# Last MLP step moved from the seven-product path to the per-chunk schedule, with a later start for the decode work

A Trainium2 kernel in Tile, reviewed for correctness before it was run.

## The reference

~~~python
import jax, jax.numpy as jnp
from jax import lax
import numpy as np
D_MODEL = 1024
BATCH = 1
SEQ = 2048
DEPTH = 1
DEC_BATCH = 8
DEC_SEQ = 4
PAST_LEN = 2048
PAGE_SIZE = 128
MIX_W = D_MODEL
M_WIDTH = MIX_W // 2
M_HEADS = 4
M_DV = M_WIDTH // M_HEADS
M_DK = M_DV // 2
QK_W = 2 * M_HEADS * M_DK
CONV_W = 4
CHUNK = 128
A_WIDTH = MIX_W - M_WIDTH
A_HEADS = 8
A_HD = A_WIDTH // A_HEADS
A_KV = 2
A_GROUP = A_HEADS // A_KV
KV_W = A_KV * A_HD
WINDOW = 128
D_FF = 4 * D_MODEL
P_DIM = 256
PROJ_W = QK_W + 2 * M_WIDTH + 2 * M_HEADS + A_WIDTH + 2 * KV_W
EPS = 1e-6
kernel_name = "hymba_mlstm_swa_sink_decode_step"
F32 = jnp.float32
def rms_norm(x, g):
    xf = x.astype(F32)
    y = xf * lax.rsqrt(jnp.mean(xf * xf, axis=-1, keepdims=True) + EPS)
    return (y * g.astype(F32)).astype(x.dtype)
def split_projection(z):
    sizes = (QK_W, M_WIDTH, M_WIDTH, 2 * M_HEADS, A_WIDTH, KV_W, KV_W)
    cuts = [int(c) for c in np.cumsum(sizes)[:-1]]
    return jnp.split(z, cuts, axis=-1)
def short_conv(u, buf, w):
    T = u.shape[1]
    up = jnp.concatenate([buf.astype(u.dtype), u], axis=1)
    out = sum(w[j] * up[:, j:j + T] for j in range(CONV_W))
    return jax.nn.silu(out), up[:, T:]
def mlstm_heads(qk, v, gates, b_gates):
    B, T, _ = qk.shape
    q, k = jnp.split(qk, 2, axis=-1)
    q = q.reshape(B, T, M_HEADS, M_DK).transpose(0, 2, 1, 3).astype(F32) * (M_DK ** -0.5)
    k = k.reshape(B, T, M_HEADS, M_DK).transpose(0, 2, 1, 3).astype(F32)
    v = v.reshape(B, T, M_HEADS, M_DV).transpose(0, 2, 1, 3).astype(F32)
    g = gates.astype(F32) + b_gates.astype(F32)
    ig = g[..., :M_HEADS].transpose(0, 2, 1)
    lf = jax.nn.log_sigmoid(g[..., M_HEADS:]).transpose(0, 2, 1)
    return q, k, v, ig, lf
def mlstm_chunk(state, blk):
    c_prev, n_prev, m_prev = state
    q, k, v, ig, lf = blk
    L = q.shape[2]
    b = jnp.cumsum(lf, axis=-1)
    causal = jnp.tril(jnp.ones((L, L), dtype=bool))
    log_d = jnp.where(causal, b[..., :, None] - b[..., None, :] + ig[..., None, :], -jnp.inf)
    log_inter = b + m_prev[..., None]
    m_t = jnp.maximum(log_inter, jnp.max(log_d, axis=-1))
    w_intra = jnp.exp(log_d - m_t[..., None])
    w_inter = jnp.exp(log_inter - m_t)
    s = jnp.einsum('bhtd,bhsd->bhts', q, k) * w_intra
    num = jnp.einsum('bhts,bhsv->bhtv', s, v) + w_inter[..., None] * jnp.einsum('bhtd,bhdv->bhtv', q, c_prev)
    den = jnp.sum(s, axis=-1) + w_inter * jnp.einsum('bhtd,bhd->bht', q, n_prev)
    h = num / jnp.maximum(jnp.abs(den), jnp.exp(-m_t))[..., None]
    b_last = b[..., -1]
    log_w = b_last[..., None] - b + ig
    m_new = jnp.maximum(b_last + m_prev, jnp.max(log_w, axis=-1))
    w_k = jnp.exp(log_w - m_new[..., None])
    decay = jnp.exp(b_last + m_prev - m_new)
    c_new = decay[..., None, None] * c_prev + jnp.einsum('bhs,bhsd,bhsv->bhdv', w_k, k, v)
    n_new = decay[..., None] * n_prev + jnp.einsum('bhs,bhsd->bhd', w_k, k)
    return (c_new, n_new, m_new), h
def mlstm_prompt(q, k, v, ig, lf):
    B, H, T, _ = q.shape
    nc = T // CHUNK
    def to_chunks(a):
        return jnp.moveaxis(a.reshape((B, H, nc, CHUNK) + a.shape[3:]), 2, 0)
    init = (jnp.zeros((B, H, M_DK, M_DV), F32), jnp.zeros((B, H, M_DK), F32), jnp.zeros((B, H), F32))
    final, h = lax.scan(mlstm_chunk, init, tuple(to_chunks(a) for a in (q, k, v, ig, lf)))
    h = jnp.moveaxis(h, 0, 2).reshape(B, H, T, M_DV)
    return final, h
def mlstm_output(h, o, g):
    B, H, T, _ = h.shape
    hn = h * lax.rsqrt(jnp.mean(h * h, axis=-1, keepdims=True) + EPS)
    hn = hn * g.astype(F32).reshape(M_HEADS, 1, M_DV)
    hn = hn.transpose(0, 2, 1, 3).reshape(B, T, M_WIDTH)
    return (jax.nn.sigmoid(o.astype(F32)) * hn).astype(o.dtype)
def alibi_slopes():
    return jnp.exp2(-8.0 * jnp.arange(1, A_HEADS + 1, dtype=F32) / A_HEADS).reshape(A_KV, A_GROUP)
def sink_softmax(scores, sinks):
    s = sinks.astype(F32).reshape(A_KV, A_GROUP)[:, :, None, None]
    m = jnp.maximum(jnp.max(scores, axis=-1, keepdims=True), s)
    e = jnp.exp(scores - m)
    return e / (jnp.sum(e, axis=-1, keepdims=True) + jnp.exp(s - m))
def swa_prompt(q, k, v, sinks):
    B, T = q.shape[:2]
    nb = T // WINDOW
    qb = q.reshape(B, nb, WINDOW, A_KV, A_GROUP, A_HD).astype(F32)
    kb = k.reshape(B, nb, WINDOW, A_KV, A_HD).astype(F32)
    vb = v.reshape(B, nb, WINDOW, A_KV, A_HD).astype(F32)
    pad = ((0, 0), (1, 0), (0, 0), (0, 0), (0, 0))
    kk = jnp.concatenate([jnp.pad(kb, pad)[:, :-1], kb], axis=2)
    vv = jnp.concatenate([jnp.pad(vb, pad)[:, :-1], vb], axis=2)
    qi = jnp.arange(WINDOW)[:, None] + WINDOW
    si = jnp.arange(2 * WINDOW)[None, :]
    d = qi - si
    band = (d >= 0) & (d <= WINDOW)
    not_first = jnp.arange(nb)[:, None, None] > 0
    valid = band[None] & (not_first | (si >= WINDOW)[None])
    scores = jnp.einsum('bnqkgd,bnskd->bnkgqs', qb, kk) * (A_HD ** -0.5)
    scores = scores - alibi_slopes()[:, :, None, None] * d.astype(F32)
    scores = jnp.where(valid[None, :, None, None], scores, -jnp.inf)
    p = sink_softmax(scores, sinks)
    out = jnp.einsum('bnkgqs,bnskd->bnqkgd', p, vv)
    return out.reshape(B, T, A_WIDTH)
def swa_sample(q, k, v, k_buf, v_buf, sinks):
    B, T = q.shape[:2]
    k_all = jnp.concatenate([k_buf.astype(k.dtype), k], axis=1)
    v_all = jnp.concatenate([v_buf.astype(v.dtype), v], axis=1)
    qi = jnp.arange(T)[:, None] + WINDOW
    si = jnp.arange(WINDOW + T)[None, :]
    d = qi - si
    valid = (d >= 0) & (d <= WINDOW)
    qh = q.reshape(B, T, A_KV, A_GROUP, A_HD).astype(F32)
    scores = jnp.einsum('bqkgd,bskd->bkgqs', qh, k_all.astype(F32)) * (A_HD ** -0.5)
    scores = scores - alibi_slopes()[:, :, None, None] * d.astype(F32)
    scores = jnp.where(valid, scores, -jnp.inf)
    p = sink_softmax(scores, sinks)
    out = jnp.einsum('bkgqs,bskd->bqkgd', p, v_all.astype(F32)).reshape(B, T, A_WIDTH)
    return out, k_all[:, T:], v_all[:, T:]
def decoder_layer(x, p, lp, state):
    B, T, _ = x.shape
    xn = rms_norm(x, lp['norm_mix_pre'])
    qk_raw, v_m, o_m, gates, q_a, k_a, v_a = split_projection(xn @ lp['w_in'])
    q_a = q_a.reshape(B, T, A_HEADS, A_HD)
    k_a = k_a.reshape(B, T, A_KV, A_HD)
    v_a = v_a.reshape(B, T, A_KV, A_HD)
    if state is None:
        conv_buf = jnp.zeros((B, CONV_W - 1, QK_W), x.dtype)
    else:
        c0, n0, m0, conv_buf, k_buf, v_buf = state
    qk, conv_new = short_conv(qk_raw, conv_buf, lp['conv_w'])
    q, k, v, ig, lf = mlstm_heads(qk, v_m, gates, lp['b_gates'])
    if state is None:
        (c_new, n_new, m_new), h = mlstm_prompt(q, k, v, ig, lf)
        att = swa_prompt(q_a, k_a, v_a, lp['attn_sinks'])
        k_new, v_new = k_a[:, -WINDOW:], v_a[:, -WINDOW:]
    else:
        init = (c0.astype(F32), n0.astype(F32), m0.astype(F32))
        (c_new, n_new, m_new), h = mlstm_chunk(init, (q, k, v, ig, lf))
        att, k_new, v_new = swa_sample(q_a, k_a, v_a, k_buf, v_buf, lp['attn_sinks'])
    y_m = mlstm_output(h, o_m, lp['mlstm_norm'])
    y_a = rms_norm(att.astype(x.dtype), lp['attn_norm'])
    mix = jnp.concatenate([y_m, y_a], axis=-1) @ lp['w_out']
    x = x + rms_norm(mix, lp['norm_mix_post'])
    u = rms_norm(x, lp['norm_ffn_pre'])
    f = jnp.square(jax.nn.relu(u @ lp['w_up'])) @ lp['w_down']
    x = x + rms_norm(f, lp['norm_ffn_post'])
    x = x + jax.nn.sigmoid(x @ lp['w_pgate']) * (p @ lp['w_pproj'])
    return x, (c_new, n_new, m_new, conv_new, k_new, v_new)
def setup_inputs(seed: int = 0) -> dict:
    key = jax.random.key(seed)
    ks = jax.random.split(key, 26)
    def nrm(k, shape, s):
        return jax.random.normal(k, shape, F32) * s
    def gain(k, width):
        return 1.0 + 0.1 * jax.random.normal(k, (DEPTH, width), F32)
    b_i = nrm(ks[0], (DEPTH, M_HEADS), 0.1)
    b_f = 3.0 + nrm(ks[1], (DEPTH, M_HEADS), 0.5)
    return {
        'x_prompt': nrm(ks[2], (BATCH, SEQ, D_MODEL), 1.0),
        'x_sample': nrm(ks[3], (DEC_BATCH, DEC_SEQ, D_MODEL), 1.0),
        'p_prompt': nrm(ks[4], (DEPTH, BATCH, SEQ, P_DIM), 1.0),
        'p_sample': nrm(ks[5], (DEPTH, DEC_BATCH, DEC_SEQ, P_DIM), 1.0),
        'state_mlstm_c': nrm(ks[6], (DEPTH, DEC_BATCH, M_HEADS, M_DK, M_DV), 0.5),
        'state_mlstm_n': nrm(ks[7], (DEPTH, DEC_BATCH, M_HEADS, M_DK), 1.0),
        'state_mlstm_m': nrm(ks[8], (DEPTH, DEC_BATCH, M_HEADS), 1.0),
        'state_mlstm_conv': nrm(ks[9], (DEPTH, DEC_BATCH, CONV_W - 1, QK_W), 1.0),
        'cache_swa_k': nrm(ks[10], (DEPTH, DEC_BATCH, WINDOW, A_KV, A_HD), 1.0),
        'cache_swa_v': nrm(ks[11], (DEPTH, DEC_BATCH, WINDOW, A_KV, A_HD), 1.0),
        'norm_mix_pre': gain(ks[12], D_MODEL),
        'w_in': nrm(ks[13], (DEPTH, D_MODEL, PROJ_W), D_MODEL ** -0.5),
        'b_gates': jnp.concatenate([b_i, b_f], axis=-1),
        'conv_w': nrm(ks[14], (DEPTH, CONV_W, QK_W), CONV_W ** -0.5),
        'mlstm_norm': gain(ks[15], M_WIDTH),
        'attn_sinks': nrm(ks[16], (DEPTH, A_HEADS), 1.0),
        'attn_norm': gain(ks[17], A_WIDTH),
        'w_out': nrm(ks[18], (DEPTH, MIX_W, D_MODEL), MIX_W ** -0.5),
        'norm_mix_post': gain(ks[19], D_MODEL),
        'norm_ffn_pre': gain(ks[20], D_MODEL),
        'w_up': nrm(ks[21], (DEPTH, D_MODEL, D_FF), D_MODEL ** -0.5),
        'w_down': nrm(ks[22], (DEPTH, D_FF, D_MODEL), D_FF ** -0.5),
        'norm_ffn_post': gain(ks[23], D_MODEL),
        'w_pgate': nrm(ks[24], (DEPTH, D_MODEL, D_MODEL), D_MODEL ** -0.5),
        'w_pproj': nrm(ks[25], (DEPTH, P_DIM, D_MODEL), P_DIM ** -0.5),
    }
def reference(x_prompt, x_sample, p_prompt, p_sample, state_mlstm_c, state_mlstm_n, state_mlstm_m,
              state_mlstm_conv, cache_swa_k, cache_swa_v, norm_mix_pre, w_in, b_gates, conv_w,
              mlstm_norm, attn_sinks, attn_norm, w_out, norm_mix_post, norm_ffn_pre, w_up, w_down,
              norm_ffn_post, w_pgate, w_pproj):
    hp, hs = x_prompt, x_sample
    new_p = [[] for _ in range(6)]
    new_s = [[] for _ in range(6)]
    for i in range(DEPTH):
        lp = {
            'norm_mix_pre': norm_mix_pre[i], 'w_in': w_in[i], 'b_gates': b_gates[i],
            'conv_w': conv_w[i], 'mlstm_norm': mlstm_norm[i], 'attn_sinks': attn_sinks[i],
            'attn_norm': attn_norm[i], 'w_out': w_out[i], 'norm_mix_post': norm_mix_post[i],
            'norm_ffn_pre': norm_ffn_pre[i], 'w_up': w_up[i], 'w_down': w_down[i],
            'norm_ffn_post': norm_ffn_post[i], 'w_pgate': w_pgate[i], 'w_pproj': w_pproj[i],
        }
        hp, sp = decoder_layer(hp, p_prompt[i], lp, None)
        st = (state_mlstm_c[i], state_mlstm_n[i], state_mlstm_m[i], state_mlstm_conv[i],
              cache_swa_k[i], cache_swa_v[i])
        hs, ss = decoder_layer(hs, p_sample[i], lp, st)
        for lst, a in zip(new_p, sp):
            lst.append(a)
        for lst, a in zip(new_s, ss):
            lst.append(a)
    c_p, n_p, m_p, conv_p, k_p, v_p = [jnp.stack(l) for l in new_p]
    c_s, n_s, m_s, conv_s, k_s, v_s = [jnp.stack(l) for l in new_s]
    return (hp, hs, c_p, n_p, m_p, conv_p, k_p, v_p, c_s, n_s, m_s, conv_s, k_s, v_s)
_drawn_inputs = setup_inputs
def setup_inputs(seed=0):
    import zlib
    import numpy as np
    out = dict(_drawn_inputs(seed))
    spreads = {}
    factors = {}
    for name, (base, spread) in spreads.items():
        noise = np.random.default_rng([zlib.crc32(name.encode()), seed]).standard_normal(out[name].shape)
        drawn = base * np.exp(spread * noise) if base else spread * noise
        out[name] = __import__('jax').numpy.asarray(drawn.astype(out[name].dtype))
    for name, factor in factors.items():
        out[name] = (out[name] * factor).astype(out[name].dtype)
    return out
~~~

## The kernel before

This version passed the check below.

Parts that the change does not touch are left out, as marked.

~~~python
from contextlib import ExitStack
import numpy as np
import concourse.bass as bass
import concourse.tile as tile
from concourse import mybir
from concourse._compat import with_exitstack
F32 = mybir.dt.float32
F32R = mybir.dt.float32r
U32 = mybir.dt.uint32
BF16 = mybir.dt.bfloat16
AF = mybir.ActivationFunctionType
ALU = mybir.AluOpType
PSUM = bass.MemoryType.PSUM
DRAM = bass.MemoryType.DRAM
P = 128
D = 1024
SEQ = 2048
NB = SEQ // P
KT = D // P
DB = 8
DT = 4
NS = DB * DT
MH = 4
MK = 64
MV = 128
AH = 8
AD = 64
WIN = 128
FF = 4096
PD = 256
EPS = 1e-6
BIG = 1e30
O_QK, O_V, O_O, O_G, O_QA, O_KA, O_VA = 0, 512, 1024, 1536, 1544, 2056, 2184
CHUNKS = ((0, 1, 2), (3, 4, 5), (6, 7, 8), (9, 10, 11), (12, 13), (14, 15))
GROUPS = (
    ((0, 1, 2), (3, 4, 5)),
    ((6, 7, 8), (9, 10, 11)),
    ((12, 13), (14, 15)),
)
CMAX = 3
HS = NS // 2
UW = CMAX * P
WT = 528
FS = 2
QB = 5
SPACE = 6.0
MPACE = 3.0
GBUF = 2
UENG = "d", "d", "ppp", "ppp", "", "p", "pp"
FAST = 2, 2, 2
TSP = 1.4
WBUF = 5
WIDE = 4
DECW = 5.0
DECF = 1.0
UPW = 7.0, 7.0
UPS = 2.8, 3.5
XTW = 2.5, 2.5
XTS = 2.8, 2.8
LBUF = 3
MIXW = 6.0
LODVE = 2
STEPS = FF // (FS * P)
STORE = 2
EMBW = 3.0
RAWS, PAIRS = 5, 7
def shape_constants():
    ident = np.eye(P, dtype=np.float32)
    s = np.arange(P)[:, None]
    t = np.arange(P)[None, :]
    mask = np.where(s <= t, 0.0, BIG).astype(np.float32)
    bt = np.arange(NS)
    ok = (bt[:, None] // DT == bt[None, :] // DT) & (bt[:, None] <= bt[None, :])
    masks = np.zeros((P, NS), np.float32)
    masks[:NS] = np.where(ok, 0.0, BIG)
    q = np.arange(P)[:, None] + WIN
    k = np.arange(2 * WIN)[None, :]
    d = q - k
    bias = np.zeros((P, 4, 2 * WIN), np.float32)
    for j in range(4):
        bias[:, j] = np.where((d >= 0) & (d <= WIN), -(2.0 ** -(j + 1)) * d, -BIG)
    row = np.arange(P)
    rg, rb, rt = row // NS, (row % NS) // DT, row % DT
    kb = np.concatenate([np.repeat(np.arange(DB), WIN), np.repeat(np.arange(DB), DT)])
    kp = np.concatenate([np.tile(np.arange(WIN), DB), WIN + np.tile(np.arange(DT), DB)])
# ... lines 86 to 114 left out
class Flow:
    def __init__(self, tc):
        self.tc, self.pe, self.t, self.sides = tc, tc.nc.tensor, 0.0, []
    def issue(self, ins, out, x, passes):
# ... lines 119 to 122 left out
        us = max(0.107, passes * n / 2400.0)
        self.t += us / 2 if out.shape[0] == 64 and passes == 4 else us
    def matmul(self, out, lhsT, rhs, start, stop):
        ins = self.pe.matmul(out, lhsT, rhs, start=start, stop=stop)
# ... lines 127 to 140 left out
    def tick(self):
        for s in self.sides:
            if s.gens and s.ready <= self.t:
                self.step(s)
    def wait(self, us):
        end = self.t + us
        while self.t < end:
# ... lines 148 to 153 left out
            self.tick()
    def drain(self, s):
        while s.gens:
            if s.ready > self.t:
# ... lines 158 to 165 left out
def hybrid_layer(ctx: ExitStack, tc: tile.TileContext, A, O):
    nc = tc.nc
    act, dve, pool = nc.scalar, nc.vector, nc.gpsimd
    pe = Flow(tc)
    swa, mls, tsp = pe.side(), pe.side(), pe.side()
    dma, put = nc.sync.dma_start, nc.gpsimd.dma_start
    here = tc.keep_in_program_order
# ... lines 173 to 184 left out
    const = ctx.enter_context(tc.tile_pool(name="const", bufs=1))
    dram = ctx.enter_context(tc.tile_pool(name="dram", bufs=1, space=DRAM))
    ps_mm = ctx.enter_context(tc.tile_pool(name="ps_mm", bufs=3, space=PSUM))
    ps_s = ctx.enter_context(tc.tile_pool(name="ps_s", bufs=2, space=PSUM))
    ps_m = ctx.enter_context(tc.tile_pool(name="ps_m", bufs=2, space=PSUM))
    ps_o = ctx.enter_context(tc.tile_pool(name="ps_o", bufs=1, space=PSUM))
    def psum(pool_, nm):
        return pool_.tile([P, 512], F32, tag="ps", name=nm)
# ... lines 193 to 195 left out
    def split_gain(hi, lo, src, g):
        n = src.shape[2]
        t = jp.tile([P, 4, P], F32, tag="g", name="g" + tname(), bufs=GBUF)[: src.shape[0], : src.shape[1], :n]
# ... lines 199 to 211 left out
    class Ring:
        def __init__(self, es, nm, raws, pairs):
            self.nm = nm
            self.raw = es.enter_context(tc.tile_pool(name=nm + "raw", bufs=raws))
            self.pair = es.enter_context(tc.tile_pool(name=nm + "pair", bufs=pairs))
            self.n = 0
            self.plan, self.ready, self.kept, self.uses, self.later = None, [], {}, {}, []
        def tile(self, n):
            self.n += 1
            t = self.pair.tile([P, 2 * WT], F32R, tag="w", name=f"{self.nm}{self.n}")
            return t[:, : 2 * n].rearrange("p (e n) -> p e n", e=2)
        def keep(self, key, t):
            self.kept[key] = dram.tile(list(t.shape), U32, name=f"{self.nm}k{len(self.kept)}")
            self.later.append((self.n, key, t))
        def store(self):
            while self.later and self.later[0][0] + STORE <= self.n:
                _, key, t = self.later.pop(0)
                here(put(self.kept[key], t.bitcast(U32)))
        def get(self, key, n, make):
            t = self.tile(n)
# ... lines 232 to 239 left out
        def load(self, n):
            return self.raw.tile([P, WT], F32, tag="r", name=f"{self.nm}r{self.n}")[:, :n]
        def product(self, key, i, src):
            def make(h, l):
                if i == 0:
                    self.blocks = []
                    for e in range(2):
                        t = self.wide.tile([P, KT // 2, 2 * P], F32, tag="w", name=f"{self.nm}b{self.n}{e}")
# ... lines 248 to 255 left out
                elif i == 3:
                    self.last = self.tile(512)
# ... lines 258 to 261 left out
                wsplit(h, l, (a11, a12, a11, a22, None, a21, a12)[i], next(eng))
            if i == 4 and key not in self.kept:
                t = self.last
                if self.uses[key] > 1:
# ... lines 266 to 315 left out
    small = ctx.enter_context(tc.tile_pool(name="small", bufs=6))
# ... lines 317 to 319 left out
    def plan():
# ... lines 321 to 338 left out
                    )
        def row(w, k, half):
            src = w[k * P : (k + 1) * P, half * 512 : half * 512 + 512]
            return (w.tensor.name, k, half), lambda key: ring.row(key, src, 512)
        def heads(k, half):
            src = w_out[512:1024, half * 512 : half * 512 + 512]
            return ("heads", k, half), lambda key: ring.heads(key, src, k, 512)
        def product(s, i):
            return ("p", s, i), lambda key: ring.product(key, i, w_up[:, s * FS * P : (s + 1) * FS * P])
        def two(s, q):
            rows = w_up[q * P : (q + 2) * P, s * FS * P : (s + 1) * FS * P].rearrange("(k p) n -> p k n", p=P)
            return ("u", s, q), lambda key: ring.multi(key, [(0, FS * P, rows)], 2, FS * P)
        for gi in range(len(GROUPS)):
            for ci in range(2):
                for half in range(2):
                    for k in range(4):
                        yield row(w_out, k, half)
                    for k in range(4):
                        yield heads(k, half)
            for s in range(STEPS):
                if s >= FAST[gi]:
                    for i in range(7):
                        yield product(s, i)
                else:
                    for q in pairs:
                        yield two(s, q)
                for half in (0, 1, 0, 1) if s == 0 else (0, 1):
                    for k in range(s * FS, (s + 1) * FS):
                        yield row(w_down, k, half)
            for ci in range(2):
                for half in range(2):
                    embed = 0 if half == 0 and ci == 0 else 4
                    for k in range(KT):
                        if k == embed:
                            for e in range(2):
                                yield row(w_pp, e, half)
                        yield row(w_pg, k, half)
    ring.set_plan(plan())
    tpA = ctx.enter_context(tc.tile_pool(name="tpA", bufs=1))
    jp = ctx.enter_context(tc.tile_pool(name="jp", bufs=1))
    es_proj = ExitStack()
    xpool = es_proj.enter_context(tc.tile_pool(name="xpool", bufs=3))
    xq = {}
    def load_x(src, n, nm):
        x = xpool.tile([P, D], F32, tag="x", name=nm)
        dma(x[:n], src)
        return x
    xq[0] = load_x(xp[0:P, :], P, "x0")
    nca = A["const_a"].shape[1]
    ident = const.tile([P, P], F32, name="ident")
    dma(ident, A["const_a"][:, 0:P])
    nhalf = const.tile([P, 1], F32, name="nhalf")
    pool.memset(nhalf, -0.5)
    ones = const.tile([P, 1], F32, name="ones")
    pool.memset(ones, 1.0)
    rsa = const.tile([P, NB], F32, name="rsa")
    rq = const.tile([P, NB + 1, 2], F32, name="rq")
    prow = const.tile([32, P], F32, name="prow")
    pcol = const.tile([P, 32], F32, name="pcol")
# ... lines 398 to 400 left out
    bi = const.tile([MH, 2], F32, name="bi")
    sink = const.tile([P, AH], F32, name="sink")
# ... lines 403 to 416 left out
    def row_rstd(x, n, dim, tag, nm, pin=lambda i: i):
        t = small.tile([P, 3], F32, tag="rs" + tag, name=nm + "t")
        junk = jp.tile([P, D], BF16, tag="j", name=nm + "j", bufs=2)
# ... lines 420 to 423 left out
    class Chunk:
        def __init__(self, pool_, nm):
            self.h, self.l = (
                [pool_.tile([P, KT // 2, UW], F32R, tag=f"{t}{e}", name=f"{nm}{t}{e}") for e in range(2)]
# ... lines 428 to 462 left out
    yd = [[dram.tile([P, 512], F32, name=f"yd{b}{e}") for e in range(2)] for b in range(NB)]
    yds = [dram.tile([NS, 512], F32, name=f"yds{e}") for e in range(2)]
    x1d = [dram.tile([P, D], F32, name=f"x1d{b}") for b in range(NB)]
    x1ds = dram.tile([NS, D], F32, name="x1ds")
    es1 = ExitStack()
    keep = es1.enter_context(tc.tile_pool(name="keep", bufs=1, side="right"))
    cst = keep.tile([P, nca - P], F32, name="cst")
# ... lines 470 to 472 left out
    gpre = keep.tile([P, D], F32, name="gpre")
    dma(gpre, A["norm_mix_pre"][0:1, :].broadcast_to((P, D)))
    zsd = dram.tile([NS, 2312], F32, name="zsd")
    Z_V, Z_O, Z_QK, Z_QA, Z_G, Z_KA, Z_VA = 0, 512, 1024, 1536, 2048, 2056, 2184
    hist0 = keep.tile([P, 4, 3], F32, name="hist0")
    pool.memset(hist0, 0.0)
    zero = keep.tile([MH, P], F32, name="zero")
    pool.memset(zero, 0.0)
    pm = es1.enter_context(tc.tile_pool(name="pm", bufs=1, side="right"))
    sm = es1.enter_context(tc.tile_pool(name="sm", bufs=2, side="right"))
    es0 = ExitStack()
    pw = es0.enter_context(tc.tile_pool(name="pw", bufs=1, side="right"))
    sw = es0.enter_context(tc.tile_pool(name="sw", bufs=2, side="right"))
    cv_pool = es_proj.enter_context(tc.tile_pool(name="cv", bufs=2))
# ... lines 487 to 490 left out
    def sample_evac(ps, n, zoff, nm):
        t = cv_pool.tile([NS, 512], F32, tag="se", name=nm + "se", bufs=1)
        join2(t[:, :n], ps[:, :n], t[:, :n])
        put(zsd[:, zoff : zoff + n], t[:, :n])
    C = None
# ... lines 496 to 510 left out
    def project(ci, blocks):
        nonlocal hist, stS, chunk
        nb = len(blocks)
        W = nb * P
# ... lines 515 to 531 left out
        Kh = pw.tile([P, 2, (CMAX + 1) * P], F32R, tag="Kh", name=f"Kh{ci}", bufs=2)
        Kl = pw.tile([P, 2, (CMAX + 1) * P], F32R, tag="Kl", name=f"Kl{ci}", bufs=2)
# ... lines 534 to 539 left out
        def window_keys(i):
            b = blocks[i]
            kd = pw.tile([P, 2, 2, AD], F32, tag="kd", name=f"kd{b}", bufs=2)
# ... lines 543 to 548 left out
        def gates_values(i):
# ... lines 550 to 554 left out
            gv = pw.tile([P, 264], F32, tag="gv", name=f"gvs{b}", bufs=2 * CMAX + 1)
# ... lines 556 to 558 left out
        if ci == 0:
            x = chunk = Chunk(tpA, "x0")
            tsp.add(parameters())
        for i in range(nb):
            if ci == 0:
                transpose_x(x, blocks, i, 0, ps_m)
            transpose_x(x, blocks, i, 1, ps_mm)
            if ci == 0 and i + 1 < nb:
                norm_x(xq[blocks[i + 1]], P, f"x{blocks[i + 1]}")
            pe.tick()
            if ci == 0:
                gates_values(i)
        if sample:
            stS = keep.tile([P, KT, 2 * NS], F32R, name="stS")
# ... lines 573 to 576 left out
        if ci == 0:
            pe.drain(tsp)
        if sample:
            samp(wg, 264, Z_G, "g")
        r["qa"] = []
        for half in range(2):
            wa = by2(ring.take(4))
            for m in (2 * half, 2 * half + 1):
# ... lines 585 to 590 left out
                if m == QB - 4:
                    pe.drain(swa)
                t = pw.tile([P, 2, CMAX * P], F32R, tag="qa", name=f"qas{ci}{m}", bufs=QB)
                for s in range(2):
# ... lines 595 to 610 left out
        nh = pm.tile([P, 4, 3], F32, tag="hist", name=f"hist{ci}", bufs=2)
        r["qk"] = []
        for half in range(2):
            wq = by2(ring.take(4))
            for m in (2 * half, 2 * half + 1):
# ... lines 616 to 621 left out
                u = cv_pool.tile([P, 3 + CMAX * P], F32, tag="u", name=f"u{ci}{m}")
# ... lines 623 to 625 left out
                acc = cv_pool.tile([P, CMAX * P], F32, tag="acc", name=f"acc{ci}{m}")
# ... lines 627 to 629 left out
                th = cv_pool.tile([P, CMAX * P], F32, tag="th", name=f"th{ci}{m}", bufs=1)
                act.activation(th[:, :W], acc[:, :W], AF.Tanh)
                if m == QB - 4:
                    pe.drain(mls)
                if m == 1:
                    act.activation(r["R"][:, 1:4, :W], r["R"][:, 1:4, :W], AF.Exp)
                t = pm.tile([P, CMAX * P], F32, tag="qk", name=f"qks{ci}{m}", bufs=QB)
# ... lines 637 to 643 left out
        for nm, zoff in (("v", Z_V), ("o", Z_O)):
# ... lines 645 to 651 left out
            for k in range(KT):
# ... lines 653 to 657 left out
                if sample:
                    if k == 0:
                        psS = psum(ps_mm, "sp" + nm)
                    mm2s(psS, stS[:, k], (h[:, :512], l[:, :512]), k == 0, k == KT - 1)
                if nm == "v" and k == 3:
                    gate_columns(ci, blocks, r)
                if nm == "o":
                    if k == 3:
                        chunk = Chunk(tpA, f"x{ci + 1}")
                    if k > 3 and k - 4 < len(nxt):
                        if last:
                            mix_heads(chunk, k - 4, nxt[k - 4], ys[k - 4])
                        else:
                            transpose_x(chunk, nxt, k - 4, 0, ps_m)
            for i, b in enumerate(blocks):
                ps = pss[i]
                if nm == "v":
                    t = pm.tile([P, MH, 130], F32, tag="v", name=f"vs{b}", bufs=CMAX)
# ... lines 676 to 678 left out
                else:
                    t = pm.tile([P, 512], F32, tag="o", name=f"os{b}", bufs=CMAX)
# ... lines 681 to 691 left out
    def load_y(pool_, tag, b):
        src = yds if b == "s" else yd[b]
        t = pool_.tile([P, D], F32, tag=tag, name=f"y_{b}")
# ... lines 695 to 706 left out
    def gates(ci, blocks, r):
        nb = len(blocks)
        W = nb * P
        R = pm.tile([MH, 4, CMAX * P], F32, tag="R", name=f"R{ci}")
# ... lines 711 to 719 left out
    def gate_scans(ci, blocks, r):
        nonlocal mprev
        nb = len(blocks)
        W = nb * P
        R = r["R"]
        lf, bt = R[:, 1], R[:, 3]
        Mt = pm.tile([MH, CMAX * P], F32, tag="Mt", name=f"Mt{ci}")
        mp = pm.tile([MH, CMAX + 1], F32, tag="mp", name=f"mp{ci}", bufs=2)
# ... lines 728 to 746 left out
        mbd = dram.tile([MH, CMAX * P], F32, tag="mbd", name=f"mbd{ci}", bufs=2)
        act.dma_start(mbd[:, :W], Mt[:, :W])
        r["mbd"] = mbd
    def gate_columns(ci, blocks, r):
        nb = len(blocks)
        W = nb * P
        R = r["R"]
# ... lines 754 to 767 left out
        col = pm.tile([P, 72], F32, tag="col", name=f"col{ci}", bufs=2)
# ... lines 769 to 774 left out
    def mlstm_finish(num, e_col, sig, y, n, nm):
        t = small.tile([P, 24], F32, tag="fin", name=nm + "f", bufs=2)
# ... lines 777 to 780 left out
        junk = jp.tile([P, MV], BF16, tag="jm", name=nm + "jm")
# ... lines 782 to 789 left out
    def mlstm_chunk(r, blocks):
# ... lines 791 to 795 left out
        def weights(i):
            Wt = sm.tile([P, MH, P], F32, tag="Wt", name=f"Wt{blocks[i]}")
# ... lines 798 to 803 left out
        def finish():
            if todo and len(r.get("o", ())) == len(blocks):
                i, num = todo.pop(0)
                y = sm.tile([P, 512], F32, tag="ym", name=f"ym{blocks[i]}")
# ... lines 808 to 811 left out
        for i, b in enumerate(blocks):
# ... lines 813 to 819 left out
            kw = sm.tile([P, MH, MK], F32, tag="kw", name=f"kw{b}")
# ... lines 821 to 834 left out
            num = sm.tile([P, MH, 130], F32, tag="num", name=f"num{b}")
# ... lines 836 to 856 left out
            Cn = sm.tile([P, 2, 130], F32, tag="C", name=f"C{b}")
# ... lines 858 to 864 left out
            C = Cn
# ... lines 866 to 871 left out
    def swa_chunk(r, blocks):
# ... lines 873 to 876 left out
        def scores(i, j):
            b, lo = blocks[i], start(i)
            if j == 0:
                ts[i] = sw.tile([P, 32], F32, tag="swt", name=f"swt{b}")
# ... lines 881 to 887 left out
            s_ = sw.tile([P, 2, 2 * P + 2], F32, tag="s", name=f"s{b}{j}", bufs=3)
# ... lines 889 to 904 left out
        def turn(i, j):
# ... lines 906 to 908 left out
            pt = sw.tile([P, 2, 2, P], F32, tag="pt", name=f"pt{b}{j}")
# ... lines 910 to 914 left out
        def values(i, j):
# ... lines 916 to 927 left out
            y = sw.tile([P, 512], F32, tag="ya", name=f"ya{b}")
            act.copy(y.rearrange("p (j q) -> p j q", j=4), pO)
            put(yd[b][1], y)
            sq = sw.tile([P, 512], F32, tag="ya", name=f"sq{b}")
            act.activation(sq.rearrange("p (j q) -> p j q", j=4), pO, AF.Square)
            ss = sw.tile([P, P], F32, tag="ss", name=f"ss{b}", bufs=1)
# ... lines 934 to 952 left out
    NCB = 808
    def decode_mlstm(sp):
        cb = sp.tile([P, NCB], F32, name="cb")
# ... lines 956 to 961 left out
        zqk = sp.tile([NS, 512], F32, name="zqk")
        put(zqk, zsd[:, Z_QK : Z_QK + 512])
        zg = sp.tile([NS, 2 * MH], F32, name="zg")
# ... lines 965 to 972 left out
        hrow = sp.tile([DB * 3, 512], F32, name="hrow")
# ... lines 974 to 979 left out
        u = sp.tile([P, 4, DB, 7], F32, name="su")
        dve.tensor_copy(u[:, :, :, 0:3], ph[:, 0:96].rearrange("p (m b j) -> p m b j", m=4, b=DB))
        dve.tensor_copy(u[:, :, :, 3:7], ph[:, 128:256].rearrange("p (m b j) -> p m b j", m=4, b=DB))
        acc = sp.tile([P, 4, DB, DT], F32, name="sacc")
# ... lines 984 to 987 left out
        th = sp.tile([P, 4, DB, DT], F32, name="sth")
        act.activation(th, acc, AF.Tanh)
        qk = sp.tile([P, 4, NS], F32, name="sqk")
# ... lines 991 to 996 left out
        mps = sp.tile([MH, DB], F32, name="mps")
        put(mps, A["state_mlstm_m"].rearrange("l b h -> h (l b)"))
        lf = sp.tile([MH, 2, NS], F32, name="slf")
# ... lines 1000 to 1005 left out
        R = sp.tile([MH, 5, NS], F32, name="sR")
# ... lines 1007 to 1010 left out
        mnew = sp.tile([MH, 2, DB], F32, name="mnew")
# ... lines 1012 to 1024 left out
        col = sp.tile([NS, 16], F32, name="scol")
        dve.tensor_copy(col, pc[:NS, 0:16])
        dec8 = sp.tile([DB, MH], F32, name="dec8")
# ... lines 1028 to 1032 left out
        dec = sp.tile([P, 16], F32, name="sdec")
# ... lines 1034 to 1038 left out
        Wt = sp.tile([NS, MH, NS], F32, name="sW")
# ... lines 1040 to 1050 left out
        va = sp.tile([NS, MH, 130], F32, name="sva")
# ... lines 1052 to 1054 left out
        num = sp.tile([NS, MH, 130], F32, name="snum")
# ... lines 1056 to 1064 left out
        q2 = sp.tile([NS, MH, 2, MK], F32, name="sq2")
        for e in range(2):
            dve.tensor_copy(q2[:, :, e], pq[:NS, 0:256].rearrange("p (h d) -> p h d", h=MH))
        kw = sp.tile([NS, MH, MK], F32, name="skw")
# ... lines 1069 to 1073 left out
        qm = sp.tile([P, MH, 4, NS], F32, name="sqm")
        for h in range(MH):
            dve.tensor_tensor(qm[:, h], bc(pq2[:, h * NS : (h + 1) * NS], 1, 4), qmask, ALU.mult)
        cs = sp.tile([P, 4, MH, 130], F32, name="scs")
# ... lines 1078 to 1082 left out
        nrow = sp.tile([DB // 2 * MH, 2, MK], F32, name="snr")
# ... lines 1084 to 1104 left out
        so = sp.tile([NS, 512], F32, name="sso")
# ... lines 1106 to 1108 left out
        y = sp.tile([NS, 512], F32, name="sym")
        mlstm_finish(num, col[:, 8:12], so, y, NS, "dm")
        put(yds[0], y)
        for h in range(MH):
            km = sp.tile([NS, DB, MK], F32, tag="skm", name=f"skm{h}", bufs=1)
# ... lines 1114 to 1133 left out
        ncol = sp.tile([P, 16], F32, name="snc")
# ... lines 1135 to 1142 left out
    def decode_swa(sp):
        nk = DB * WIN + NS
        bias_s = sp.tile([P, nk], F32, name="bias_s")
        put(bias_s, A["const_b"][:, NCB : NCB + nk])
        zqa = sp.tile([NS, 512], F32, name="zqa")
        put(zqa, zsd[:, Z_QA : Z_QA + 512])
        zkv = sp.tile([NS, 256], F32, name="zkv")
        put(zkv, zsd[:, Z_KA : Z_KA + 256])
        y = sp.tile([NS, 512], F32, name="sya")
        kc = sp.tile([WIN, DB, 128], F32, name="skc")
        vc = sp.tile([WIN, DB, 128], F32, name="svc")
        put(kc, A["cache_swa_k"].rearrange("l b s k d -> s (l b) (k d)"))
        put(vc, A["cache_swa_v"].rearrange("l b s k d -> s (l b) (k d)"))
        snk = sp.tile([P, 2], F32, name="ssnk")
# ... lines 1157 to 1165 left out
        qt = sp.tile([AD, 2, P], F32, name="sqt")
# ... lines 1167 to 1169 left out
        for kv in range(2):
            kts = sp.tile([AD, nk], F32, tag="skts", name=f"skts{kv}", bufs=1)
# ... lines 1172 to 1181 left out
            s_ = sp.tile([P, nk], F32, tag="sss", name=f"sss{kv}", bufs=1)
            t = sp.tile([P, 8], F32, tag="sst", name=f"sst{kv}", bufs=2)
# ... lines 1184 to 1203 left out
            pts = sp.tile([P, 9, P], F32, tag="spts", name=f"spts{kv}", bufs=1)
# ... lines 1205 to 1226 left out
    def decode():
        yield DECW
        for dec in (decode_mlstm, decode_swa):
            with tc.tile_pool(name=dec.__name__, bufs=1, side="right", reuse_waits="tile") as sp:
                for us in dec(sp):
                    yield DECF * us
    for ci, blocks in enumerate(CHUNKS):
        project(ci, blocks)
    pe.drain(swa)
    for o, c0 in ((6, 8), (7, 136)):
        put(O[o].rearrange("l b s k d -> (l b s) (k d)"), prev["va"][:, c0 : c0 + 128])
    es_proj.close()
    es0.close()
    es2 = ExitStack()
    tpB = es2.enter_context(tc.tile_pool(name="tpB", bufs=1, reuse_waits="tile"))
    fpA = es2.enter_context(tc.tile_pool(name="fpA", bufs=3, reuse_waits="tile"))
    fpB = es2.enter_context(tc.tile_pool(name="fpB", bufs=3, reuse_waits="tile"))
    gp = es2.enter_context(tc.tile_pool(name="gp", bufs=1, reuse_waits="tile"))
    es_lp = ExitStack()
    lp = es_lp.enter_context(tc.tile_pool(name="lp", bufs=LBUF, reuse_waits="tile"))
    def open_lp():
        nonlocal es_lp, lp
        es_lp = ExitStack()
        lp = es_lp.enter_context(tc.tile_pool(name="lp", bufs=LBUF, side="right", reuse_waits="tile"))
    def gain(src, nm):
        g = gp.tile([P, D], F32, tag="g", name=nm)
# ... lines 1253 to 1255 left out
    def load(src, n, nm):
        t = lp.tile([P, D], F32, tag="ld", name=nm)
# ... lines 1258 to 1260 left out
    def finished(b, half, g, scale):
        n, nm = tok(b)
        if half == 0:
            ms[b] = small.tile([P, 6], F32, tag="ms", name=f"ms{nm}", bufs=8)
        v = f[b][:n, half * 512 : half * 512 + 512]
        junk = jp.tile([P, D], BF16, tag="j", name=f"j{nm}{half}", bufs=2)
# ... lines 1267 to 1287 left out
    def join_s(dst, ps, w, nm):
        t = lp.tile([P, D], F32, tag="ld", name=nm + "j")
        join2(dst, ps[:, :w], t[:NS, :w])
    def post_mix(b, src, x1dst):
# ... lines 1292 to 1296 left out
        junk = jp.tile([P, D], BF16, tag="j", name=f"ju{nm}", bufs=2)
# ... lines 1298 to 1302 left out
    def mix_load(gi, ci, c, sample):
        x = yt[ci] = chunk_tile(ci, f"yt{gi}{ci}")
        sample = sample and ci == 0
        if sample:
            yt["s"] = sp2.tile([P, KT, 2 * NS], F32R, tag="s", name="sy2")
# ... lines 1308 to 1320 left out
    def mix_mm(gi, ci, c, sample):
        x = yt[ci]
        sample = sample and ci == 0
        for b in c:
            f[b] = (fpA if ci == 0 else fpB).tile([P, D], F32, tag="f", name=f"f{b}")
        if sample:
            f["s"] = fpA.tile([P, D], F32, tag="f", name="fs")
            sy = yt["s"]
        for half in range(2):
# ... lines 1330 to 1349 left out
            if sample:
                join_s(f["s"][:NS, hs], psS, 512, f"mo{half}")
                finished("s", half, gpost, 1.0 / 32)
    def mix_post(gi, ci, c, sample):
        x = ut[ci] = chunk_tile(ci, f"ut{gi}{ci}")
        for b in c:
            post_mix(b, xp[b * P : (b + 1) * P, :], x1d[b])
        if sample and ci == 0:
            post_mix("s", xs, x1ds)
        yield UPW[ci]
# ... lines 1360 to 1371 left out
    yt[0] = chunk
    tsp.add(mix_load(0, 1, GROUPS[0][1], False))
    mix_mm(0, 0, GROUPS[0][0], False)
    pe.drain(mls)
    for e in range(2):
        er = slice(e * MK, (e + 1) * MK)
# ... lines 1378 to 1383 left out
    cvo = sm.tile([3, 512], F32, tag="ym", name="cvo")
    dve.tensor_copy(cvo, pcv[:3, :])
    put(O[5].rearrange("l b j c -> (l b j) c"), cvo)
    es1.close()
    pe.drain(tsp)
    es_lp.close()
    hp = es2.enter_context(tc.tile_pool(name="hp", bufs=5, reuse_waits="tile"))
    wp = es2.enter_context(tc.tile_pool(name="wp", bufs=WBUF, reuse_waits="tile"))
    sp2 = es2.enter_context(tc.tile_pool(name="sp2", bufs=2, reuse_waits="tile"))
    open_lp()
    dec = pe.side()
    def mlp(gi, chunks, sample):
        nonlocal gffn
        gffn = gain(A["norm_ffn_post"], f"gffn{gi}")
        G = f"{gi}"
        if sample:
            f["t"] = es2.enter_context(tc.tile_pool(name="ft", bufs=1, reuse_waits="tile")).tile(
                [P, KT, len(chunks[1]) * P + NS], F32, name="ft"
            )
        def up(s, ci, wu, hid):
            c = chunks[ci]
            W = len(c) * P + (HS if sample else 0)
            x = ut[ci]
            for ft in range(FS):
                nm = f"{G}{s}{ci}{ft}"
                fs_ = slice(ft * P, (ft + 1) * P)
                ps = psum(ps_mm, "up" + nm)
                for k in range(KT):
                    w = [t[:, k % 2, fs_] for t in wu[k // 2]]
                    mm3(ps[:, :W], w, x.at(k, slice(0, W)), k == 0, k == KT - 1)
                    pe.tick()
                t = wp.tile([P, UW], F32, tag="re", name="re" + nm)[:, :W]
                hidden(s, ci, ft, t, ps[:, :W], hid)
                pe.tick()
        def hidden(s, ci, ft, t, src, hid):
# ... lines 1419 to 1421 left out
            hid[ci, ft] = [hp.tile([P, UW], F32R, tag=f"h{e}", name=f"h{e}{nm}") for e in "hl"]
            split(*(y[:, :W] for y in hid[ci, ft]), t)
            if sample and ci == 1:
                for y, z in zip(hid[0, ft], hid[1, ft]):
                    pool.tensor_copy(z[:, W : W + HS], y[:, W - HS : W].bitcast(F32))
        def temp(nm, n):
            return ring.wide.tile([P, KT // 2, 2 * P], F32, tag="w", name=f"{nm}{G}")[:, :, :n]
        def sums():
            nonlocal X
            W = len(chunks[0]) * P + (HS if sample else 0)
            B = [[[y[:, :, :W] for y in ut[ci].part(e, slice(0, W))] for e in range(2)] for ci in range(2)]
            T = [[tp.tile([P, KT // 2, W], F32R, name=f"t{i}{e}{G}") for e in "hl"] for i in range(3)]
            n = W // 2
            for q in range(2):
                c = slice(q * n, (q + 1) * n)
                (b11, b21), (b12, b22) = [[[y[:, :, c].bitcast(F32) for y in b] for b in B[ci]] for ci in range(2)]
                t1, t2, t4 = [temp(f"ts{i}{q}", n) for i in range(3)]
                eng = pool if q and gi > 0 else dve
                eng.tensor_tensor(t1, b12[0], b11[0], ALU.subtract)
                yield TSP
# ... lines 1442 to 1459 left out
            X = [*B[0], T[1], B[1][0], T[2], T[0], B[1][1]]
# ... lines 1461 to 1472 left out
        def up_both(s, X, hid):
            W = X[0][0].shape[2]
            nm = f"{G}{s}"
            turn = iter(X)
            def product(n):
                ps = psum(ps_s, f"up{nm}{n}")[:, :W]
                w, x = ring.take()[0], next(turn)
                for k in range(4):
# ... lines 1481 to 1483 left out
            t = [wp.tile([P, UW], F32, tag="re", name=f"re{nm}{n}")[:, :W] for n in range(4)]
            add = lambda out, a, b: dve.tensor_tensor(out, a, b, ALU.add)
            act.copy(t[0], product(1))
            add(t[1], product(2), t[0])
            hidden(s, 0, 0, t[1], t[1], hid)
            add(t[0], product(6), t[0])
            add(t[2], product(7), t[0])
            add(t[3], product(4), t[2])
            hidden(s, 0, 1, t[3], t[3], hid)
            ps = product(5)
            add(t[2], ps, t[2])
            add(t[0], ps, t[0])
            hidden(s, 1, 1, t[2], t[2], hid)
            add(t[0], product(3), t[0])
            hidden(s, 1, 0, t[0], t[0], hid)
        def accumulate(s, ci, names, w, x, out, hid):
            ps = {}
            def mm(i, ft):
                if ft == 0:
                    ps[i] = psum(ps_mm, f"dn{G}{s}{names[i]}")[:, : out(i).shape[1]]
                mm3(ps[i], w(i, ft), x(i, ft), ft == 0, ft == FS - 1)
                pe.tick()
            ahead = 3 if s == 0 else 1
            for i0 in range(0, len(names), ahead):
                part = range(i0, min(i0 + ahead, len(names)))
                for ft in range(FS):
                    for i in part:
                        mm(i, ft)
                        if ft == FS - 1:
                            if s == 0:
                                act.copy(out(i), ps[i])
                            else:
                                dve.tensor_tensor(out(i), out(i), ps[i], ALU.add)
                            yield i
        def down(s, ci, half, wd, hid):
            c = chunks[ci]
            if sample and ci == 1:
                W = len(c) * P + NS
                names = [f"{half}t{m}" for m in range(4)]
                w = lambda m, ft: [t[:, m * P : (m + 1) * P] for t in wd[ft]]
                x = lambda m, ft: [t[:, :W] for t in hid[1, ft]]
                out = lambda m: f["t"][:, 4 * half + m]
            else:
                names = [f"{half}{b}" for b in c]
                w = lambda i, ft: [t[:, cols(i)] for t in hid[ci, ft]]
                x = lambda i, ft: wd[ft]
                out = lambda i: f[c[i]][:, half * 512 : half * 512 + 512]
            for i in accumulate(s, ci, names, w, x, out, hid):
                if s == STEPS - 1 and not (sample and ci == 1):
                    finished(c[i], half, gffn, rq[:, c[i], 1:2])
                pe.tick()
        def down_weights():
            return [[t[:, :512] for t in w] for w in ring.take(FS)]
        X = None
        for s in range(STEPS):
            hid = {}
            fast = s >= FAST[gi]
            if not fast:
                wu = ring.take(4)
            if s == 0:
                up(s, 0, wu, hid)
                for half in range(2):
                    down(s, 0, half, down_weights(), hid)
                pe.drain(tsp)
                up(s, 1, wu, hid)
                for half in range(2):
                    down(s, 1, half, down_weights(), hid)
                continue
            if s == FAST[gi] - 1:
                pe.drain(dec)
                es_lp.close()
                es_t = ExitStack()
                tp = es_t.enter_context(tc.tile_pool(name="tp", bufs=1, side="right", reuse_waits="tile"))
                ring.wide = es_t.enter_context(tc.tile_pool(name="wide", bufs=WIDE, side="right", reuse_waits="tile"))
                tsp.add(sums())
            if fast:
                up_both(s, X, hid)
            else:
                up(s, 0, wu, hid)
                up(s, 1, wu, hid)
                if s == FAST[gi] - 1:
                    pe.drain(tsp)
                    last_sum()
            if s == STEPS - 1:
                es_t.close()
                open_lp()
            wd = [down_weights() for half in range(2)]
            for ci in range(2):
                for half in range(2):
                    down(s, ci, half, wd[half], hid)
                if s == STEPS - 1:
                    yield ci
    def post_ffn(b, x1src):
        n, nm = tok(b)
        i = NB if b == "s" else b
        x = load(x1src, n, f"x1_{nm}")
        rs = rstd(b)
        dve.tensor_tensor(rs, rs, rq[:n, i, 0:1], ALU.mult)
        residual(b, rs, x)
    def finish(b, half, pg, pv, n, nm, last):
        hs = slice(half * 512, half * 512 + 512)
        t = gw.tile([P, 512], F32, tag="sg", name=f"sg{nm}{half}")
        act.activation(t[:n], pg, AF.Tanh, scale=0.5)
        dve.scalar_tensor_tensor(t[:n], t[:n], 1.0, pv, ALU.add, ALU.mult)
        o = gw.tile([P, 512], F32, tag="ot", name=f"ot{nm}{half}")
        dve.scalar_tensor_tensor(o[:n], t[:n], 0.5, f[b][:n, hs], ALU.mult, ALU.add)
        dst = y_s[:, hs] if b == "s" else y_p[b * P : (b + 1) * P, hs]
        (dma if last else put)(dst, o[:n])
    def gate_post(gi, ci, c, sample):
        x = xt[ci] = chunk_tile(ci, f"xt{gi}{ci}")
        sample = sample and ci == 1
        if sample:
            yield 1.0
# ... lines 1597 to 1615 left out
        if sample:
            xt["s"] = sp2.tile([P, KT, 2 * NS], F32R, tag="s", name="sx2")
            transpose_split_s(f["s"], xt["s"], KT, ps_m, "xts")
    def gate_embed(gi, ci, c, sample):
        ph = gw.tile([P, 2, CMAX * P], F32R, tag="ph", name=f"ph{gi}{ci}")
        pl = gw.tile([P, 2, CMAX * P], F32R, tag="pl", name=f"pl{gi}{ci}")
        xt["p", ci] = (ph, pl)
        sample = sample and ci == 1
        ts = [gw.tile([P, PD], F32, tag="p", name=f"p{b}", bufs=CMAX + 1) for b in (*c, "s")[: len(c) + sample]]
        for t, b in zip(ts, c):
# ... lines 1626 to 1632 left out
        if sample:
            xt["ps"] = gw.tile([P, 2, 2 * NS], F32R, tag="sp", name="sp_", bufs=1)
            transpose_split_s(ts[-1], xt["ps"], 2, ps_m, "pts")
    def gate_mm(gi, ci, c, sample, ready):
        banks = (ps_s, ps_s, ps_o)
        sample = sample and ci == 1
        for half in range(2):
            hs = slice(half * 512, half * 512 + 512)
            ph, pl = xt["p", ci]
            pvs, jv = [], None
            def embed():
# ... lines 1644 to 1650 left out
                if sample:
# ... lines 1652 to 1654 left out
                    jv = gw.tile([P, 512], F32, tag="jv", name=f"jv{half}", bufs=1)
                    join_s(jv[:NS], pvS, 512, f"jv{half}")
            if half == 0 and ci == 0:
                embed()
            if half == 0:
# ... lines 1660 to 1662 left out
            for k in range(0, KT, 2):
                if k == 4 and not pvs:
                    embed()
                w = [[t[:, :512] for t in w] for w in ring.take(2)]
# ... lines 1667 to 1677 left out
            if sample:
                jg = gw.tile([P, 512], F32, tag="jg", name=f"jg{half}", bufs=1)
                join_s(jg[:NS], pgS, 512, f"jg{half}")
                finish("s", half, jg[:NS], jv[:NS], NS, "s", True)
    for gi, chunks in enumerate(GROUPS):
        sample = gi == len(GROUPS) - 1
        part = [(gi, ci, c, sample) for ci, c in enumerate(chunks)]
        if gi > 0:
            pe.drain(tsp)
            tsp.add(mix_load(*part[1]))
            gpost = gain(A["norm_mix_post"], f"gpost{gi}")
            if gi == 1:
                dec.add(decode())
            mix_mm(*part[0])
        pe.drain(tsp)
        tsp.add(mix_post(*part[0]))
        mix_mm(*part[1])
        pe.drain(tsp)
        tsp.add(mix_post(*part[1]))
        for ci in mlp(gi, chunks, sample):
            if ci == 0:
                es_gw = ExitStack()
                gw = es_gw.enter_context(tc.tile_pool(name="gw", bufs=2, reuse_waits="tile"))
                tsp.add(gate_embed(*part[0]))
                tsp.add(gate_post(*part[0]))
        def first_ready():
            pe.drain(tsp)
            tsp.add(gate_embed(*part[1]))
            tsp.add(gate_post(*part[1]))
        gate_mm(*part[0], first_ready)
        pe.drain(tsp)
        if gi + 1 < len(GROUPS):
            tsp.add(mix_load(gi + 1, 0, GROUPS[gi + 1][0], gi + 2 == len(GROUPS)))
        gate_mm(*part[1], lambda: None)
        es_gw.close()
    es_lp.close()
    es2.close()
_INS = [
    "x_prompt", "x_sample", "p_prompt", "p_sample", "state_mlstm_c", "state_mlstm_n", "state_mlstm_m",
# ... lines 1717 to 1720 left out
_OUTS = [
# ... lines 1722 to 1725 left out
def kernel(**inputs):
# ... lines 1727 to 1733 left out
    for name, a in named.items():
        arrays[f"in_{name}_dram"] = a
        ins[name] = nc.dram_tensor(f"in_{name}_dram", a.shape, mybir.dt.from_np(a.dtype), kind="ExternalInput").ap()
    outs = [
        nc.dram_tensor(f"out_{i}_dram", shape, F32, kind="ExternalOutput").ap() for i, shape in enumerate(_OUTS)
# ... lines 1739 to 1744 left out
~~~

## The change

The last of the sixteen MLP steps now uses the same order as the first. It computes one chunk's up-projection and both halves of its down-projection, then does the same for the other chunk. Chunk 0 therefore finishes early, and its gate preparation can overlap chunk 1's remaining matmuls. The weight plan is changed to match: plain `two` rows instead of seven products, and the down rows taken twice. The decode side also starts later, with `DECW` raised from 5 to 20.

~~~diff
--- before.py
+++ after.py
@@ -50,9 +50,9 @@
 FAST = 2, 2, 2
 TSP = 1.4
 WBUF = 5
 WIDE = 4
-DECW = 5.0
+DECW = 20.0
 DECF = 1.0
 UPW = 7.0, 7.0
 UPS = 2.8, 3.5
 XTW = 2.5, 2.5
@@ -60,8 +60,9 @@
 LBUF = 3
 MIXW = 6.0
 LODVE = 2
 STEPS = FF // (FS * P)
+ENDS = 0, STEPS - 1
 STORE = 2
 EMBW = 3.0
 RAWS, PAIRS = 5, 7
 def shape_constants():
@@ -355,15 +356,15 @@
                         yield row(w_out, k, half)
                     for k in range(4):
                         yield heads(k, half)
             for s in range(STEPS):
-                if s >= FAST[gi]:
+                if FAST[gi] <= s < STEPS - 1:
                     for i in range(7):
                         yield product(s, i)
                 else:
                     for q in pairs:
                         yield two(s, q)
-                for half in (0, 1, 0, 1) if s == 0 else (0, 1):
+                for half in (0, 1, 0, 1) if s in ENDS else (0, 1):
                     for k in range(s * FS, (s + 1) * FS):
                         yield row(w_down, k, half)
             for ci in range(2):
                 for half in range(2):
@@ -1502,9 +1503,9 @@
                 if ft == 0:
                     ps[i] = psum(ps_mm, f"dn{G}{s}{names[i]}")[:, : out(i).shape[1]]
                 mm3(ps[i], w(i, ft), x(i, ft), ft == 0, ft == FS - 1)
                 pe.tick()
-            ahead = 3 if s == 0 else 1
+            ahead = 3 if s in ENDS else 1
             for i0 in range(0, len(names), ahead):
                 part = range(i0, min(i0 + ahead, len(names)))
                 for ft in range(FS):
                     for i in part:
@@ -1536,19 +1537,23 @@
             return [[t[:, :512] for t in w] for w in ring.take(FS)]
         X = None
         for s in range(STEPS):
             hid = {}
-            fast = s >= FAST[gi]
+            fast = FAST[gi] <= s < STEPS - 1
             if not fast:
                 wu = ring.take(4)
-            if s == 0:
-                up(s, 0, wu, hid)
-                for half in range(2):
-                    down(s, 0, half, down_weights(), hid)
-                pe.drain(tsp)
-                up(s, 1, wu, hid)
-                for half in range(2):
-                    down(s, 1, half, down_weights(), hid)
+            if s in ENDS:
+                if s > 0:
+                    es_t.close()
+                    open_lp()
+                for ci in range(2):
+                    if ci == 1 and s == 0:
+                        pe.drain(tsp)
+                    up(s, ci, wu, hid)
+                    for half in range(2):
+                        down(s, ci, half, down_weights(), hid)
+                    if s > 0:
+                        yield ci
                 continue
             if s == FAST[gi] - 1:
                 pe.drain(dec)
                 es_lp.close()
@@ -1563,17 +1568,12 @@
                 up(s, 1, wu, hid)
                 if s == FAST[gi] - 1:
                     pe.drain(tsp)
                     last_sum()
-            if s == STEPS - 1:
-                es_t.close()
-                open_lp()
             wd = [down_weights() for half in range(2)]
             for ci in range(2):
                 for half in range(2):
                     down(s, ci, half, wd[half], hid)
-                if s == STEPS - 1:
-                    yield ci
     def post_ffn(b, x1src):
         n, nm = tok(b)
         i = NB if b == "s" else b
         x = load(x1src, n, f"x1_{nm}")
~~~

## The check

The check is the build for the chip, then a run in the instruction-level simulator with its race detector on. The run must end, and the outputs must be finite and agree with the reference within bounds. The ways it can end:

A. it passes
B. a data race: two accesses to the same memory (SBUF, PSUM or DRAM) that nothing orders, a PSUM bank conflict among them
C. a semaphore race: a wait that different increments can meet, or an increment or clear that is not ordered with a wait and can change what the wait sees
D. deadlock or hang: instructions wait on each other for ever, whether the build finds the cycle, the simulator stops, or the run times out
E. NaN or inf turns up in an output or on the way
F. wrong values: finite, but they differ from the reference by more than the check allows
G. a read of memory that was never written or still holds another tile's data, or an access out of bounds
H. the build refuses the kernel: no space, an operand or instruction that the hardware rules do not allow, or a check of the builder such as low-precision accumulation
I. the chip stops the program with an error

## The review, before the run

**Highest risk: what `ut[1]` holds at step 15.** `STEPS` is 16 and `FAST` is 2, so steps 0 and 1 are plain, 2 to 14 use `up_both`, and 15 is now plain again. Plain `up` reads `x = ut[ci]` and `x.at(k, ...)` for k = 0..7. No earlier version ran `up` after the sums were formed.

The sums are a Winograd form. The additions in `up_both` fix the right-hand operands:
- P1 takes B11 and P2 takes B21.
- P6 takes T2 = B22 − T1, and P7 takes T3 = B22 − B12.
- P4 takes T4, P5 takes T1 = B12 − B11, and P3 takes B22.

That is three raw blocks and four sums, but `T = [... for i in range(3)]` allocates only three sum tiles, and the temporaries are named `t1, t2, t4`. The operand list is `X = [*B[0], T[1], B[1][0], T[2], T[0], B[1][1]]`, consumed in the order 1, 2, 6, 7, 4, 5, 3. Product 7 therefore reads `B[1][0]`, and it needs T3 there.

`B[1][0]` is a view, `ut[1].part(0, ...)`, which is B12 itself. So T3 must be written over B12. This also explains why `last_sum()` runs only after `up(s, 1, wu, hid)` at `s == FAST[gi] - 1`: its matmuls were the last to read raw B12. The body of `last_sum` is not shown, but no other place for T3 is visible.

At step 15, `up(s, 1, ...)` therefore multiplies `w_up` rows 0..511 by T3 and rows 512..1023 by the correct B22. Chunk 0 is unharmed, since B11 and B21 stay raw. For chunk 1, 256 of the 4096 hidden features are wrong in every group.

Pre-activation variance rises by about 1.5 times, with finite values. The error in `f` is very roughly a third of its rms, and `rms_norm` scales `f` to order one before it is added to x. The prompt output for chunk 1's blocks would be wrong far above rounding. In the last group half of the sample rows are affected too: the `HS` columns carried by chunk 1.

The read is of initialised memory in the same live tile, and Tile orders it after the write. No race or stale-tile report should come first.

**Ring plan against takes.** At step 15 the plan yields four `two` items, then `w_down` halves 0, 1, 0, 1. The code takes 4, then 2+2, then 2+2, so keys and counts agree. Four held `wu` pairs plus two down pairs make 6 of 7 slots, the same as step 0.

**Kept weights.** `("u", 15, q)` is used three times and each step-15 down row six times. The reuse distance is that of step 0. Safe.

**Pools.** `es_t.close()` now precedes the step-15 matmuls. The seven products of step 14 are already taken, and the next products come in the next group after `ring.wide` is reopened. `lp` reopens on the right before `gw` opens, as before.

**Early `yield 0`.** `gate_post` may claim chunk 0's tile while chunk 1 runs. `ut[0]` had its last reader in `up(15, 0)`, so the reuse is ordered.

**PSUM and hidden tiles.** `ahead = 3` matches the three `ps_mm` banks, and the four transposed names split 3 + 1. Four hidden tiles per tag fit in `bufs=5`. For the sample columns, `hid[0, ft]` exists before chunk 1 copies from it.

**`finished`.** It is called once per block and half, after the last addition, and the sample exception is unchanged.

**`DECW = 20`.** Only the first wait of the decode side changes, and the later decode steps move with it. `pe.drain(dec)` at step 1 still completes it before `es_lp.close()`, so the right-side pool order holds.

The place that deserves the least trust is `up(s, ci, wu, hid)` at `s == STEPS - 1`, `ci == 1`.

Chances: A 6%, B 1%, C 0.5%, D 3%, E 0.5%, F 86%, G 1%, H 1.5%, I 0.5%.
Forecast: F.

## The result

The version gave wrong values.

~~~text
output 0 (1, 2048, 1024): relative error 1.587e-01 (under 2e-2 is asked for); farthest at (0, 1975, 919): 0.6404106616973877 for -1.6958152055740356
output 1 (8, 4, 1024): relative error 1.582e-01 (under 2e-2 is asked for); farthest at (1, 2, 905): -1.365605115890503 for 0.383536159992218
output 2 (1, 1, 4, 64, 128): relative error 3.138e-06 (under 2e-2 is asked for); farthest at (0, 0, 1, 35, 93): 6.468674659729004 for 6.46872615814209
output 3 (1, 1, 4, 64): relative error 2.252e-06 (under 2e-2 is asked for); farthest at (0, 0, 1, 35): 2.2739710807800293 for 2.27398943901062
output 4 (1, 1, 4): relative error 8.214e-07 (under 2e-2 is asked for); farthest at (0, 0, 2): 0.6986465454101562 for 0.6986455917358398
output 5 (1, 1, 3, 512): relative error 4.356e-07 (under 2e-2 is asked for); farthest at (0, 0, 0, 454): -2.715325117111206 for -2.715322971343994
output 6 (1, 1, 128, 2, 64): relative error 3.958e-07 (under 2e-2 is asked for); farthest at (0, 0, 44, 0, 42): -2.4836575984954834 for -2.4836549758911133
output 7 (1, 1, 128, 2, 64): relative error 3.967e-07 (under 2e-2 is asked for); farthest at (0, 0, 3, 1, 63): 4.181982517242432 for 4.181980133056641
output 8 (1, 8, 4, 64, 128): relative error 2.140e-06 (under 2e-2 is asked for); farthest at (0, 7, 0, 28, 81): -5.03483772277832 for -5.034892559051514
output 9 (1, 8, 4, 64): relative error 1.910e-06 (under 2e-2 is asked for); farthest at (0, 0, 0, 60): 4.872779846191406 for 4.872801780700684
output 10 (1, 8, 4): relative error 8.421e-07 (under 2e-2 is asked for); farthest at (0, 1, 1): 0.5878969430923462 for 0.587894082069397
output 11 (1, 8, 3, 512): relative error 4.949e-07 (under 2e-2 is asked for); farthest at (0, 1, 1, 312): -3.1620798110961914 for -3.162083625793457
output 12 (1, 8, 128, 2, 64): relative error 8.447e-08 (under 2e-2 is asked for); farthest at (0, 3, 126, 0, 2): 4.004923343658447 for 4.004926681518555
output 13 (1, 8, 128, 2, 64): relative error 9.083e-08 (under 2e-2 is asked for); farthest at (0, 1, 124, 1, 59): 2.7346060276031494 for 2.7346031665802
~~~

## Why

**The fault.** At step 15 the change sends chunk 1 through plain `up`, which reads `x = ut[ci]` by `x.at(k, slice(0, W))` for k = 0..7. Half of that tile no longer holds the activations.

`sums()` sets up B11 and B21 from chunk 0 and B12 and B22 from chunk 1. The additions in `up_both` are those of Winograd's form. With the order 1, 2, 6, 7, 4, 5, 3 and `X = [*B[0], T[1], B[1][0], T[2], T[0], B[1][1]]`, product 7 takes `B[1][0]`. That product needs T3 = B22 − B12. `T` has only three tiles, and they go to products 6, 4 and 5. `B[1][0]` is `ut[1].part(0, ...)`, so the storage of B12 holds T3. The body of `last_sum` is left out. The write is inferred from product 7's operand, from the earlier version's correct results, and from `last_sum()` being called only after `up(s, 1, wu, hid)`.

**Order of events.** In each group, steps 0 and 1 run plain `up` on raw data, then `last_sum()` runs. Steps 2 to 14 run `up_both`. At step 15, `up(15, 1)` forms W1ᵀ(B22 − B12) + W2ᵀB22 where W1ᵀB12 + W2ᵀB22 is wanted. Chunk 0 reads B11 and B21, which stay raw. The 256 hidden features of step 15 are wrong for chunk 1 only.

**The size of the error.** With unit-variance inputs the wrong pre-activation has variance 1.5 and no correlation with the right one. For squared ReLU the mean squares are 1.5 (right) and 3.375 (wrong), and the cross term is 0.5 · 0.75 = 0.375. The wrong `f` therefore has a cosine of about 5856 / √(6144 · 6624) ≈ 0.918 with the right one. After normalisation this is an error of about 0.405, or about 0.41 with the shift in the sigmoid gate.

The output's variance is near 3.35. Chunk 1 holds blocks 3–5, 9–11 and 14–15, which is 8 of 16. So 0.41 / 1.83 · √½ ≈ 0.16, against the reported `1.587e-01` and `1.582e-01`. This assumes the tool's relative error is a ratio of norms.

The farthest prompt element is row 1975 = 15·128 + 55, in block 15, which belongs to chunk 1. Outputs 2 to 13 do not depend on the MLP, and they agree to 3.2e-6 or better.

**The repair.** None is shown. The smallest supported one puts step 15 back on the product path: `fast = s >= FAST[gi]`, the plan's `if s >= FAST[gi]`, step 15 out of `ENDS`, and the old closing of `es_t` and the old `yield ci` restored. This gives the code that passed, except for `DECW`. With `DECW = 20.0` kept it is not run. It removes the cause, because no plain `up` then reads the overwritten half. It gives up the per-chunk order.

To keep the new order, B12 could be rebuilt before `es_t.close()` from B22 − T3 or from T1 + B11 and split back into `B[1][0]`. Alternatively T3 could have a tile pair of its own: 2 · 4 · 384 · 4 bytes = 12 KiB per partition at three blocks. Neither is run, and whether the space exists is not shown.

`DECW`, `ahead = 3 if s in ENDS`, the doubled `w_down` rows and the early `yield ci` play no part in this arithmetic. They were not run apart from the fault.

**Not settled.** No run shows the contents of `ut[1]`, and the error per block is not printed. Sample row 6 (element (1, 2)) fits if chunk 1 carries the first 16 sample tokens. The copy of chunk 0's share behind chunk 1's suggests this, but the mapping is in lines left out.

## On a chip

Yes: a chip would compute the same wrong outputs, because the overwritten half is valid, ordered data and the wrong operand is multiplied without any error. This rests on the code, read as above; no chip run is shown.

## The review in hindsight

The review was right in cause and letter. The step that decided it was to match the operands of `up_both` to the entries of `X`. That gave four sums but only `range(3)` tiles, so `B[1][0]` had to hold the fourth. It then asked who still reads `ut[1]` as raw data, and found the new `up` at step 15. The late call of `last_sum()` supported the reading, though its body was out of sight.

One estimate was loose. "very roughly a third of its rms" came without working. Counting both second moments gives about 0.4, and carrying that through the residual and the half of the rows affected gives the reported 0.16.

## What to carry to other kernels

When a change moves a loop trip from a transformed path back to the plain one, list every tile the plain path reads and check that no setup step of the transformed path has overwritten it. Count the values an algorithm needs against the tiles allocated; a missing tile can mean that some input is reused in place. Tile's ordering does not help here: the read comes properly after the write and the result is finite, so at run time it shows in a comparison with the reference and not as a race or a stale read.
